# A change to a kernel

A Trainium2 kernel in Tile. Each change is traced through the code before it is run; then its result is given, and at the end why.

## The inputs

From the reference program:

~~~python
D_MODEL = 1024
BATCH = 1
SEQ = 256
DEPTH = 2
GRID_W = 64
CTX_LEN = 256
GLA_HEADS = 4
GLA_DK = 64
GLA_DV = 128
GLA_RANK = 16
GLA_TAU = 16.0
GLA_CHUNK = 64
GQA_HEADS = 8
GQA_KV_HEADS = 2
GQA_HD = 64
Q_BLOCK = 128
ROPE_THETA = 10000.0
SSD_HEADS = 12
SSD_HD = 64
SSD_GROUPS = 2
SSD_HPG = SSD_HEADS // SSD_GROUPS
SSD_STATE = 128
SSD_CONV = 5
SSD_CHUNK = 64
FNET_GROUPS = 4
FNET_GC = 64
N_EXPERTS = 16
N_EXPERT_GROUPS = 4
EXPERTS_PER_GROUP = N_EXPERTS // N_EXPERT_GROUPS
TOP_K = 2
D_EXPERT = 768
MOE_BLOCK = 256
GLA_QK = GLA_HEADS * GLA_DK
GLA_V = GLA_HEADS * GLA_DV
GQA_Q = GQA_HEADS * GQA_HD
GQA_KV = GQA_KV_HEADS * GQA_HD
EVEN_SPLITS = (GLA_QK, GLA_QK, GLA_V, GLA_V, GLA_RANK, GLA_RANK, GQA_Q, GQA_KV, GQA_KV)
EVEN_IN = sum(EVEN_SPLITS)
EVEN_OUT = GLA_V + GQA_Q
SSD_INNER = SSD_HEADS * SSD_HD
SSD_BC = SSD_GROUPS * SSD_STATE
SSD_CONV_CH = SSD_INNER + 2 * SSD_BC
FNET_W = FNET_GROUPS * FNET_GC
ODD_IN = sum(ODD_SPLITS)
ODD_OUT = SSD_INNER + FNET_W
~~~

The reference program's inputs, by name, type and shape:

~~~text
x: float32 [1, 256, 1024]
c: float32 [1, 1024]
ctx: float32 [1, 256, 1024]
c_ctx: float32 [1024]
ada_w: float32 [2, 1024, 6144]
ada_b: float32 [2, 6144]
ln_g: float32 [2, 2, 1024]
ln_b: float32 [2, 2, 1024]
ev_w_in: float32 [1, 1024, 2336]
ev_w_o: float32 [1, 1024, 1024]
gla_w_decay: float32 [1, 2, 16, 256]
gla_b_decay: float32 [1, 2, 256]
gla_norm_g: float32 [1, 128]
gqa_q_norm_g: float32 [1, 64]
gqa_k_norm_g: float32 [1, 64]
od_w_in: float32 [1, 1024, 2328]
od_w_o: float32 [1, 1024, 1024]
ssd_conv_w: float32 [1, 5, 1280]
ssd_conv_b: float32 [1, 1280]
ssd_dt_bias: float32 [1, 2, 12]
ssd_a_log: float32 [1, 2, 12]
ssd_d: float32 [1, 12]
ssd_norm_g: float32 [1, 768]
fnet_norm_g: float32 [1, 256]
router_w: float32 [1024, 16]
router_b: float32 [16]
exp_w_gate: float32 [2, 16, 1024, 768]
exp_w_up: float32 [2, 16, 1024, 768]
exp_w_down: float32 [2, 16, 768, 1024]
~~~

## The kernel

This version passes the check below. Parts that the changes do not touch are left out, as marked.

~~~python
import math
import numpy as np
import concourse.bass as bass
import concourse.tile as tile
from concourse import bacc, bass_utils, mybir
F32 = mybir.dt.float32
F32R = mybir.dt.float32r
BF16 = mybir.dt.bfloat16
I32 = mybir.dt.int32
U8 = mybir.dt.uint8
AF = mybir.ActivationFunctionType
OP = mybir.AluOpType
# ... lines 13 to 16 left out
PSUM = bass.MemoryType.PSUM
D = 1024
KT = 8
TC = 256
T = 512
NL = 2
ALPHA = (2.0 * NL) ** 0.25
EPS = 1e-6
# ... lines 25 to 32 stand in the diff
CONST = {}
def _cols(table, group, specs):
    off = 0
    for n, w in specs:
        table[n] = (group, off, w)
        off += w
    return off
NSMALL, NCONST = {}, {}
for _g, _v in {
    '': [('c2', 256), ('adab', 96), ('lng', 32), ('lnb', 32), ('rw', 256), ('rb', 16)],
    'A': [('bdec', 4), ('wdec', 512), ('glag', 1), ('qng', 1), ('kng', 1)],
# ... lines 44 to 46 left out
for _g, _v in {
    '': [('ident', 128), ('ones', 128), ('tokid', 4), ('sum4', 16), ('iota', 512), ('tri', 128), ('upper', 16), ('thr', 4)],
    'A': [('bd64', 128), ('rot', 128), ('cos', 256), ('sin', 256), ('reset', 512), ('mf', 64), ('mb', 64)],
# ... lines 50 to 52 left out
def _fm(v):
    return np.ascontiguousarray(np.moveaxis(v.reshape(v.shape[:-1] + (-1, 128)), -1, 0)).reshape(128, -1)
def _constants():
# ... lines 56 to 76 left out
    put('cos', np.tile(np.cos(ang), (2, 1)))
    put('sin', np.tile(np.sin(ang), (2, 1)))
# ... lines 79 to 101 left out
    rs = np.zeros((128, 1024))
# ... lines 103 to 109 left out
def host_layout(a):
# ... lines 111 to 127 left out
    for di in range(2):
# ... lines 129 to 131 left out
    put('qng', np.tile(a['gqa_q_norm_g'][0], 2)[:, None])
    put('kng', np.tile(a['gqa_k_norm_g'][0], 2)[:, None])
# ... lines 134 to 139 left out
    for n, src in (('dtb', 'ssd_dt_bias'), ('alog', 'ssd_a_log')):
# ... lines 141 to 151 left out
    o['ada'] = f(w[:, :, :15].reshape(NL, 3, 5, 3, 128, 1024).transpose(0, 1, 2, 4, 3, 5)).reshape(NL, 3, 5, 128, RING)
# ... lines 153 to 161 left out
    o['evw'] = chunks(a['ev_w_in'][0], EV_GROUPS)
    wo = a['ev_w_o'][0].copy()
    wo[512:] = wo[512:][QPERM]
    o['evo'] = chunks(wo, WO_GROUPS)
    o['odw'] = chunks(a['od_w_in'][0], OD_GROUPS)
    o['odo'] = chunks(a['od_w_o'][0], WO_GROUPS)
# ... lines 168 to 170 left out
    dn = a['exp_w_down'].reshape(NL, NE, 4, 2, 3, 32, D).transpose(0, 1, 3, 2, 5, 4, 6)
    o['ed'] = f(dn).reshape(NL, NE, 2, 128, RING)
    return o
def _r(s, n):
    return np.arange(s, s + n)
_S = np.concatenate([[0], np.cumsum((256, 256, 512, 512, 16, 16, 512, 128, 128))])
# ... lines 177 to 187 stand in the diff
    np.r_[_r(2048, 24), _r(1536, 256)],
    np.r_[_r(1792, 256), _r(768, 128)],
    _r(896, 384),
    np.r_[_r(1280, 256), _r(0, 128)],
    _r(128, 384),
    np.r_[_r(512, 256), _r(2072, 128)],
    _r(2200, 128),
]
WO_GROUPS = [_r(0, 384), _r(384, 384), _r(768, 256)]
class Chunks:
    def __init__(self, core, src, groups):
        self.core, self.src, self.groups, self.got = core, src, groups, {}
    def __getitem__(self, i):
        if i not in self.got:
            off, n = KT * sum(len(g) for g in self.groups[:i]), KT * len(self.groups[i])
            s = self.core.slots.pop(0)
            t = self.core.chunks[s][:, :n]
            self.core.nc.sync.dma_start(t, self.src[:, off:off + n])
            self.got[i] = (s, t.rearrange('p (k c) -> p k c', k=KT))
        return self.got[i][1]
    def drop(self, *idx):
# ... lines 209 to 214 stand in the diff
    def tile(self, shape, dt, tag=None, bufs=1, name=None):
        n = math.prod(shape[1:])
        t = self.t[:, self.used:self.used + n]
        self.used += n
        return t if len(shape) == 2 else t.rearrange('p (a b) -> p a b', b=shape[2])
class Core:
    def __init__(self, tc, I, O, dbg=None, stop=None):
        self.tc, self.nc, self.I, self.O = tc, tc.nc, I, O
# ... lines 223 to 229 left out
    def S(self, n):
        g, o, w = SMALL[n]
        return self.sm[g][:, o:o + w]
    def C(self, n):
        g, o, w = CONST[n]
        return self.cn[g][:, o:o + w]
    def load_params(self, pool, g):
        s = pool.tile([128, NSMALL[g]], F32, name='small' + g)
        self.nc.sync.dma_start(s, self.I['small' + g])
        c = pool.tile([128, NCONST[g]], F32, name='const' + g)
        self.nc.sync.dma_start(c, self.I['const' + g])
        self.sm[g], self.cn[g] = s, c
    def area(self, tag, shape):
        o, n = 4096 * 'boax'.index(tag), math.prod(shape[1:])
        t = self.big[:, o:o + n]
        return t if len(shape) == 2 else t.rearrange('p (a b) -> p a b', b=shape[2]) if len(shape) == 3 else \
            t.rearrange('p (a b c) -> p a b c', b=shape[2], c=shape[3])
    def ps(self, name, tag='a'):
        return self.psp.tile([128, 512], F32, tag=tag, bufs={'pj': 2, 'a': 2, 'b': 4}[tag], name=name)
    def act(self, out, x, func, **kw):
        a = self.nc.scalar.activation(out, x, func, **kw)
        if self.table is not None:
            self.tc.add_manual_dep(a.ins, self.table.ins.name, NOSYNC)
            self.table = None
        self.last_act = a
        return a
# ... lines 256 to 260 left out
    def wload(self, src, n):
# ... lines 262 to 265 left out
        if i in self.held:
            self.tc.add_manual_dep(d.ins, self.gate.name, SYNC)
            self.held.discard(i)
        return t
    def mm(self, out, lhsT, rhs, start=True, stop=True):
        i = self.nc.tensor.matmul(out, lhsT, rhs, start=start, stop=stop, skip_group_check=True)
        if self.pin:
            self.tc.keep_in_program_order(i)
    def tr(self, out, x):
        i = self.nc.tensor.transpose(out, x, self.C('ident'))
        if self.pin:
            self.tc.keep_in_program_order(i)
    def run(self):
        tc, nc = self.tc, self.nc
        with tc.tile_pool(name='const', bufs=1) as cp, tc.tile_pool(name='dram', bufs=1, space=bass.MemoryType.DRAM) as self.dram, \
                tc.tile_pool(name='psum', bufs=8, space=PSUM) as self.psp:
            self.cp = cp
            self.big = cp.tile([128, 4 * 4096], F32, name='big')
            mem = cp.tile([128, R1 * RING], F32, name='ring')
            ring1 = [mem[:, i * RING:(i + 1) * RING] for i in range(R1)]
            self.ring1, self.rest = list(range(R1)), list(range(R1, R1 + R2 + max(R3)))
            self.chunks, self.slots = ring1 + [None] * len(self.rest), list(self.ring1)
            self.sm, self.cn = {}, {}
            self.load_params(cp, '')
            self.eps = cp.tile([128, 1], F32, name='eps')
# ... lines 291 to 293 left out
            self.silu(c2, c2, self.area('b', [128, 256]))
            self.sT = c2.rearrange('p (k t) -> p k t', t=32)
            mods = [cp.tile([128, 3, 16, 2], F32, name=f'mods{l}') for l in range(NL)]
            self.mraw = mods
            self.mods = [m.rearrange('p r (h k) t -> p (r h) k t', h=2) for m in mods]
            self.layer0()
# ... lines 300 to 318 stand in the diff
            if k % 2:
                nc.sync.dma_start(self.O['out'][:, k - 1:k + 1], self.acc[:, 1, k - 1:k + 1])
    def silu(self, out, x, t):
        self.act(t, x, AF.Exp, scale=-1.0)
        self.act(t, t, AF.Ln, bias=1.0)
        self.act(t, t, AF.Exp, scale=-1.0)
        self.nc.vector.tensor_tensor(out, t, x, op=OP.mult)
    def ada(self, l, r, tag='pj'):
        nc, mods = self.nc, self.mraw[l]
        adab = self.S('adab')[:, 48 * l + 16 * r:48 * l + 16 * r + 16]
        pa = self.ps(f'ada{l}_{r}', tag)
        for unit in range(16):
            k, s = divmod(unit, 2)
            if unit % 3 == 0:
                c = unit // 3
                ch = self.wload(self.I['ada'][l, r, c], RING) if c < 5 else \
                    self.wload(self.I['adat'][l, r], 1024)
            for jj in range(2):
                j = 2 * s + jj
                o = (unit % 3) * 1024 + jj * 512
                self.mm(pa[32 * j:32 * j + 32], self.sT[:, k], ch[:, o:o + 512], start=k == 0, stop=k == KT - 1)
        row = self.tp.tile([128, 512], F32, tag='newton', bufs=2, name=f'adarow{l}_{r}')
        nc.scalar.copy(row, pa)
        pt = self.ps(f'adat{l}_{r}', tag)
        for g in range(4):
            self.tr(pt[:, g * 128:(g + 1) * 128], row[:, g * 128:(g + 1) * 128])
        nc.vector.tensor_tensor(
            mods[:, r].rearrange('p (j g) t -> p j g t', g=4),
            pt.rearrange('p (g j x) -> p j g x', g=4, j=4)[:, :, :, 0:2],
            adab.rearrange('p (j g) -> p j g', g=4).unsqueeze(3).broadcast_to([128, 4, 4, 2]),
            op=OP.add)
        if r == 0:
            nc.vector.tensor_scalar(mods[:, 0, 8:16], mods[:, 0, 8:16], 1.0, None, op0=OP.add)
        if r == 2:
            nc.vector.tensor_scalar(mods[:, 2, 0:8], mods[:, 2, 0:8], 1.0, None, op0=OP.add)
# ... lines 354 to 372 stand in the diff
        for h in range(2):
            nc.gpsimd.tensor_scalar(acc[:, h], acc[:, h], ALPHA, None, op0=OP.mult)
        with tc.tile_pool(name='lists0', bufs=1) as self.pm:
            self.open_slots(0)
            with tc.tile_pool(name='lnA', bufs=1) as lp:
                self.out_proj(0, self.I['evo'], [oT[:, i] for i in range(8)], (0, 1), self.pool_mem(lp))
            self.moe(0)
    def out_proj(self, l, src, oT, streams, mem, base=0):
        nc = self.nc
        W = Chunks(self, src, WO_GROUPS)
        vT = self.area('a', [128, KT, T])
        self.vT = vT
        g, b = self.lnp(l, 0)
        for h in streams:
            ts = slice(h * TC, h * TC + TC)
            for f in range(KT):
                p = self.ps(f'zo{l}{h}{f}', 'pj')
                for k in range(KT):
                    self.mm(p[:, :TC], W[f // 3][:, k, (f % 3) * 128:(f % 3) * 128 + 128], oT[k][:, ts.start - base:ts.stop - base],
                            start=k == 0, stop=k == KT - 1)
# ... lines 393 to 399 stand in the diff
                self.store(l, 1)
        W.drop(0, 1, 2)
        self.dump(f'vT{l}', vT.rearrange('p k t -> p (k t)'))
    def apply(self, out, cf, h, keep):
        nc = self.nc
        ts = slice(h * TC, h * TC + TC)
        for f in range(KT):
            if f % 2 and h == 1:
                nc.vector.tensor_scalar(out[:, f, ts], self.acc[:, h, f], cf[:, 0, f:f + 1], cf[:, 1, f:f + 1], op0=OP.mult, op1=OP.add)
            else:
                self.act(out[:, f, ts], self.acc[:, h, f], AF.Identity, scale=cf[:, 0, f:f + 1], bias=cf[:, 1, f:f + 1])
        if keep:
            for f in range(KT):
                nc.gpsimd.tensor_scalar(self.acc[:, h, f], self.acc[:, h, f], cf[:, 2, f:f + 1], cf[:, 3, f:f + 1],
# ... lines 414 to 417 left out
    def affine(self, g, b, l, ms, mo, h, name):
        nc = self.nc
        c = self.cp.tile([128, 4, KT], F32, tag='aff', bufs=4, name='aff' + name)
        s = self.mods[l][:, ms, :, h]
        nc.vector.tensor_tensor(c[:, 0], g, s, op=OP.mult)
        nc.vector.tensor_tensor(c[:, 1], b, s, op=OP.mult)
        nc.vector.tensor_tensor(c[:, 1], c[:, 1], self.mods[l][:, mo, :, h], op=OP.add)
# ... lines 425 to 470 stand in the diff
        oT = self.area('o', [128, 8, T])
# ... lines 472 to 524 stand in the diff
        self.act(out, out, AF.Exp, scale=-0.5)
        if t is None:
            t = self.tp.tile([128, T], F32, tag='newton', bufs=2, name='newton')[:, :out.shape[-1]]
        nc.vector.scalar_tensor_tensor(t, x, EPS / scale, out, op0=OP.add, op1=OP.mult)
# ... lines 529 to 544 stand in the diff
        if di == 0:
            nc.vector.tensor_tensor_scan(cs, self.C('reset'), mn, 0.0, op0=OP.mult, op1=OP.add)
        else:
            nc.vector.tensor_tensor_scan(cs[:, ::-1], self.C('reset'), mn[:, ::-1], 0.0, op0=OP.mult, op1=OP.add)
        return cs
    def gla_masks(self):
        nc, pa = self.nc, self.pa
        self.m8 = pa.tile([128, 2, 64], U8, name='m8')
        nc.vector.tensor_copy(self.m8[:, 0], self.C('mf'))
        nc.vector.tensor_copy(self.m8[:, 1], self.C('mb'))
# ... lines 555 to 589 stand in the diff
                    hs = slice(hh * 64, hh * 64 + 64)
                    self.mm(att[hh][cp * 64:cp * 64 + 64, pr * 64:pr * 64 + 64],
                            ke[hs, n * 64:n * 64 + 64], qe[hs, n * 64:n * 64 + 64])
            for hh in range(2):
                nc.vector.copy_predicated(self.af[hh][:, di], self.m8[:, di].unsqueeze(1).broadcast_to([128, 4, 64]),
                                          att[hh][:, :TC].rearrange('p (n l) -> p n l', l=64))
# ... lines 596 to 604 stand in the diff
                    for cp in range(2):
                        c_ = slice(cp * 64, cp * 64 + 64)
# ... lines 607 to 663 stand in the diff
            for j in range(2):
                qs = slice(strm * TC + j * 128, strm * TC + j * 128 + 128)
                sc = [self.ps(f'sc{i}{strm}{j}{c}', 'b') for c in range(2)]
                for c in range(2):
                    c_ = slice(c * 64, c * 64 + 64)
                    self.mm(sc[c][:, :nk], q[c_, qs], k[c_, :nk])
                for c in range(2):
                    mx = pt.tile([128, 3], F32, tag='mx', bufs=6, name=f'mx{i}{strm}{j}{c}')
                    nc.vector.tensor_reduce(mx[:, 0:1], sc[c][:, :nk], axis=AX.X, op=OP.max)
                    nc.vector.tensor_scalar(mx[:, 0:1], mx[:, 0:1], -0.125, None, op0=OP.mult)
                    pp = pt.tile([128, T], F32, tag='ta', bufs=8, name=f'pp{i}{strm}{j}{c}')
                    self.act(pp[:, :nk], sc[c][:, :nk], AF.Exp, bias=mx[:, 0:1], scale=0.125, accum_out=mx[:, 1:2])
# ... lines 676 to 679 left out
            for c in range(2):
                x = pt.tile([128, 4, TC], F32, tag='PT', bufs=2, name=f'PT{i}{strm}{c}')
                for b2 in range(nb // 2):
                    tp = self.ps(f'tp{i}{strm}{c}{b2}', 'b')
                    for b in range(2):
                        for j in range(2):
                            self.tr(tp[:, (b * 2 + j) * 128:(b * 2 + j + 1) * 128],
                                    P[j, c][:, (2 * b2 + b) * 128:(2 * b2 + b + 1) * 128])
                    eng = nc.scalar.copy if c else nc.vector.tensor_copy
                    eng(x[:, 2 * b2:2 * b2 + 2], tp.rearrange('p (b q) -> p b q', b=2))
                PT[c] = x
            po = self.ps(f'po{i}{strm}', 'b')
# ... lines 692 to 694 left out
            nc.vector.tensor_copy(oT[:, strm * TC:(strm + 1) * TC], po[:, :TC])
    def layer1(self):
        nc, tc = self.nc, self.tc
        with tc.tile_pool(name='mixB', bufs=1) as self.pa, tc.tile_pool(name='mixBt', bufs=1) as self.pt, \
                tc.tile_pool(name='rowB', bufs=1) as self.tp:
# ... lines 700 to 706 stand in the diff
            self.open_slots(1)
            with tc.tile_pool(name='lnB', bufs=1) as lp:
                self.out_proj(1, self.I['odo'], [oT[:, i] for i in range(8)], (1,), self.pool_mem(lp), TC)
            self.moe(1)
    def odd_mixer(self, uT):
        nc, pa, pt = self.nc, self.pa, self.pt
        lat = slice(TC, T)
        W = Chunks(self, self.I['odw'], OD_GROUPS)
        xb = self.area('o', [128, 8, T])
        bt = self.area('b', [128, 16, TC])
        cs, zs, oT = bt[:, 0:2], bt[:, 2:8], bt[:, 8:16]
        def proj(c, o, name, ts=slice(0, T), halves=False):
            p = self.ps(name, 'pj')
            n = ts.stop - ts.start
            m = 2 if halves else 1
            for h in range(m):
                hs = slice(h * n // m, (h + 1) * n // m)
# ... lines 724 to 729 stand in the diff
                self.mm(lp[32 * j:32 * j + 32], W[0][:, 2 * j + kk, 0:32], uT[:, 2 * j + kk], start=kk == 0, stop=kk == 1)
        lr = pt.tile([128, T], F32, tag='t', bufs=3, name='dtl')
        nc.vector.tensor_copy(lr, lp)
        tabs = self.dt_tables(lr)
        wb = self.S('convw').rearrange('p (t j) -> p t j', j=5)
        def conv(p, dst, t, n):
            p3, d3 = (v.rearrange('p (s l) -> p s l', l=TC) for v in (p, dst))
            self.act(dst, p, AF.Identity, scale=wb[:, t, 2:3], bias=self.S('convb')[:, t:t + 1])
            for j in (0, 1, 3, 4):
                s = j - 2
                o, i = (slice(-s, TC), slice(0, TC + s)) if s < 0 else (slice(0, TC - s), slice(s, TC))
                nc.vector.scalar_tensor_tensor(d3[:, :, o], p3[:, :, i], wb[:, t, j:j + 1], d3[:, :, o], op0=OP.mult, op1=OP.add)
            e = pt.tile([128, T], F32, tag='t', bufs=3, name=f'ce{t}')
            self.silu(dst, dst, e[:, :n])
        bsrc = [(0, 24), (0, 152)]
        for t in range(2):
            conv(proj(*bsrc[t], f'px{6 + t}', halves=True), xb[:, 6 + t], 6 + t, T)
        W.drop(0)
        for t in range(2):
            conv(proj(1, t * 128, f'pc{t}', lat), cs[:, t], 8 + t, TC)
        xsrc = [(1, 256), (2, 0), (2, 128), (2, 256), (3, 0), (3, 128)]
        for t in range(6):
            conv(proj(*xsrc[t], f'px{t}'), xb[:, t], t, T)
        W.drop(1, 2)
        xt = pa.tile([128, 4, 1024], F32, name='xt')
        for c in range(2):
            for b in range(4):
                p = self.ps(f'xt{b}{c}', 'b')
                for t in range(4):
                    self.tr(p[:, t * 128:(t + 1) * 128], xb[:, 4 * c + t, b * 128:(b + 1) * 128])
                (nc.scalar.copy if b % 2 else nc.vector.tensor_copy)(xt[:, b, c * 512:(c + 1) * 512], p)
        self.ada(1, 2)
        HS = self.ssd_states(xt, tabs)
        self.ssd_heads(xb, xt, cs, HS, tabs, oT)
        for i in range(6):
            c, o = [(3, 256), (4, 0), (4, 128), (4, 256), (5, 0), (5, 128)][i]
# ... lines 766 to 778 stand in the diff
    def dt_tables(self, lr):
        nc, pa, pt = self.nc, self.pa, self.pt
        zp = self.ps('dtz')
        self.mm(zp[:64], self.C('selsum'), lr)
        R = slice(0, 64)
        free = self.acc[:, 0].rearrange('p k t -> p (k t)')
        tabs = iter(range(4))
        def t(n):
            i = next(tabs)
            return free[R, i * T:(i + 1) * T]
# ... lines 789 to 791 left out
        self.act(e, zp[R], AF.Abs, bias=b)
        self.act(e, e, AF.Exp, scale=-1.0)
        self.act(e, e, AF.Ln, bias=1.0)
        nc.vector.tensor_scalar(dt, zp[R], b, 0.0, op0=OP.add, op1=OP.max)
        nc.vector.tensor_tensor(dt, dt, e, op=OP.add)
        na = pa.tile([64, 1], F32, name='na')
        self.act(na, self.S('alog')[R], AF.Exp)
        nc.vector.tensor_scalar(a, dt, na, -1.0, op0=OP.mult, op1=OP.mult)
        ms = self.C('resetB')
        for d, (o, m) in enumerate(((cum, ms[:, :T]), (suf, ms[:, T:]))):
            for g in range(2):
                r = slice(32 * g, 32 * g + 32)
# ... lines 804 to 809 left out
        tp = self.ps('dtt')
        tab = pa.tile([128, 8, 64], F32, name='tab')
        for j, (src, blk) in enumerate([(suf, 0), (suf, 1), (suf, 2), (suf, 3), (cum, 2), (cum, 3), (dt, 2), (dt, 3)]):
# ... lines 813 to 822 left out
        dec = pa.tile([128, 64], F32, name='dec')
        nc.vector.tensor_copy(dec, dp[:, :64])
        return cum, tab, dec
    def ssd_states(self, xt, tabs):
        nc, pa, pt = self.nc, self.pa, self.pt
        cum, tab, dec = tabs
        HS = []
        for d in range(2):
            hs = pa.tile([128, 2, 768], F32, name=f'hs{d}')
# ... lines 832 to 852 left out
    def ssd_heads(self, xb, xt, cs, HS, tabs, oT):
        nc, pa, pt = self.nc, self.pa, self.pt
        cum, tab, dec = tabs
# ... lines 856 to 867 left out
        for i in range(6):
            g = i // 3
            Y, Z, EP = self.ps(f'Y{i}', 'b'), self.ps(f'Z{i}', 'b'), self.ps(f'EP{i}', 'b')
            for hh in range(2):
# ... lines 872 to 884 left out
                hs = slice(hh * 64, hh * 64 + 64)
# ... lines 886 to 901 left out
    def ssd_norm(self, zs, oT):
        nc, pt = self.nc, self.pt
        for i in range(6):
            nc.vector.tensor_tensor(oT[:, i], oT[:, i], zs[:, i], op=OP.mult)
        for g in range(2):
            ms = self.ps(f'gs{g}')
            for j in range(3):
                sq = pt.tile([128, T], F32, tag='t', bufs=3, name=f'ysq{g}{j}')
                self.act(sq[:, :TC], oT[:, 3 * g + j], AF.Square)
                self.mm(ms[:, :TC], self.C('ones'), sq[:, :TC], start=j == 0, stop=j == 2)
            rs = pt.tile([128, TC], F32, tag='rs', bufs=2, name=f'yrs{g}')
# ... lines 913 to 916 left out
    def fnet(self, fp, oT):
        nc, pa, pt = self.nc, self.pa, self.pt
        sq = pt.tile([128, T], F32, tag='t', bufs=3, name='fsq')
        self.act(sq, fp, AF.Square)
        ms = pa.tile([128, 8], F32, name='fms')
        nc.vector.tensor_reduce(ms, sq.rearrange('p (g c) -> p g c', c=64), axis=AX.X, op=OP.add)
        rs = pa.tile([128, 8], F32, name='frs')
# ... lines 924 to 931 left out
        for ct in range(2):
# ... lines 933 to 935 left out
            pq = pt.tile([128, T], F32, tag='t', bufs=3, name=f'fpq{ct}')
# ... lines 937 to 947 left out
            p = self.ps(f'lp{l}{a}', 'pj')
# ... lines 949 to 956 left out
    def route(self, l, lg, nb):
        nc, pm, rp = self.nc, self.pm, self.rp
        def t(n, w=NE, dt=F32):
            return (pm if n == 'pos' else rp).tile([128, nb, w], dt, tag='r_' + n, bufs=1, name=f'r_{n}{l}')
# ... lines 961 to 963 left out
        ones, tri = self.sums[:, 0:128], self.sums[:, 128:256]
        nc.vector.tensor_copy(ones, self.C('ones'))
# ... lines 966 to 969 left out
        self.act(s, lg3, AF.Exp, scale=-1.0)
# ... lines 971 to 977 left out
        nc.vector.tensor_tensor(g4, s4.unsqueeze(3).broadcast_to([128, ng, 4, 4]), s4.unsqueeze(2).broadcast_to([128, ng, 4, 4]), op=OP.is_ge)
        nc.vector.tensor_tensor(ge, ge, self.C('upper').unsqueeze(1).broadcast_to([128, ng, 16]), op=OP.mult)
        gate = t('lost')
# ... lines 981 to 1001 left out
        nc.vector.tensor_tensor(gate, s, oh, op=OP.mult)
        nc.vector.tensor_reduce(sm[:, :, 0], gate, axis=AX.X, op=OP.add)
        nc.vector.reciprocal(sm, sm)
        nc.vector.tensor_tensor(gate, gate, sm.broadcast_to([128, nb, NE]), op=OP.mult)
# ... lines 1006 to 1020 left out
    def counts(self, l, count):
        nc, pm, rp = self.nc, self.pm, self.rp
# ... lines 1023 to 1038 left out
    def moe(self, l):
# ... lines 1040 to 1043 left out
        with tc.tile_pool(name=f'moe{l}', bufs=1) as pm:
# ... lines 1045 to 1081 left out
    def experts(self, l, nb, pm, rows, xg, zero, pos, number, aux):
# ... lines 1083 to 1097 left out
        def lists(nm, n, e0, pos, aux):
# ... lines 1099 to 1121 left out
            tg = pm.tile([128, 2, n, 2], F32, tag=f'tg{n}', bufs=bufs, name=f'tg{l}{nm}')
# ... lines 1123 to 1137 left out
        def gather(idx, i, S, e=None):
# ... lines 1139 to 1147 left out
        def features(nm, G, rv, xe, parts=(0, 1)):
# ... lines 1149 to 1203 left out
                p = self.ps(f'gu{l}{nm}{t}', 'pj' if m or t < 2 else 'b')
# ... lines 1205 to 1212 left out
                p = [self.ps(f'gu{l}{nm}{t}', 'pj') for t in range(2)]
# ... lines 1214 to 1277 left out
        for e in range(NE):
# ... lines 1279 to 1285 left out
            W = load_gu(e)
# ... lines 1287 to 1348 left out
~~~

## The check

Each version is built for the chip and then run in the instruction-level simulator with its race detector on. The run must end, and the outputs must be finite and agree with the reference within bounds. A version can fail by a data race, a semaphore race, a deadlock, NaN or inf, wrong values, a read of memory that it has not written, or a refusal by the build. The simulator fills memory that was never written with NaN and refuses most reads of bytes that still belong to an earlier tile. Tile gives a tile its slot at its first write; tiles of one tag take their slots in the order in which the code first writes them, while other ready work may be reordered; a deadlock over slots is found when the kernel is built. The race detector takes semaphore waits and drains, with what follows from them, as order. Queue order serves between TensorE's matmuls and transposes, except in the row-tile case below; on another engine it does not order a compute instruction's write after an earlier compute instruction's read, whatever the distance. It also counts as data races, when nothing orders them, two engines on one PSUM bank and 32-partition quadrant, reads included; two matmuls from different row tiles of one tiling mode into one bank and quadrant; and two Pool instructions in which different Q7 cores both read or both write the same 16 partitions, the cores being counted from each operand's start partition. A wait on an engine's compute instruction covers its earlier compute instructions. Most reads of SBUF or PSUM bytes last written under another tensor's name are refused, padding included.

## Change 1, to the kernel above

~~~diff
--- before.py
+++ after.py
@@ -25,8 +25,9 @@
 NE = 16
 DE = 768
 RING = 3072
+WMAX = 2560
 NONE = 1024.0
-R1, R2, R3 = 5, 4, (1, 3)
+R1, R2, R3 = 3, 4, (3, 5)
 EARLY = (1, 0)
 AREA_SLOTS = ((0, 3072, 6144, 9216), (4096, 1024, 7168, 10240))
 SMALL = {}
@@ -177,11 +178,13 @@
 _gq = _S[6] + QPERM
 EV_GROUPS = [
     np.r_[_r(_S[4], 32), _r(_S[0], 256)],
-    np.r_[_r(_S[1], 256), _r(_S[7], 128)],
-    np.r_[_r(_S[2], 256), _r(_S[8], 128)],
-    np.r_[_r(_S[2] + 256, 256), _gq[:128]],
-    _gq[128:],
-    _r(_S[3], 384),
+    _r(_S[1], 256),
+    _r(_S[2], 320),
+    np.r_[_r(_S[2] + 320, 192), _r(_S[8], 128)],
+    np.r_[_r(_S[7], 128), _gq[:128]],
+    _gq[128:384],
+    np.r_[_gq[384:], _r(_S[3], 128)],
+    _r(_S[3] + 128, 256),
     _r(_S[3] + 384, 128),
 ]
 OD_GROUPS = [
@@ -209,6 +212,10 @@
         for i in idx:
             self.core.slots.append(self.got[i][0])
             self.got[i] = None
+def together(gens):
+    gens = list(gens)
+    while gens:
+        gens = [g for g in gens if next(g, gens) is not gens]
 class Scratch:
     def __init__(self, t):
         self.t, self.used = t, 0
@@ -300,19 +307,19 @@
             if self.stop == 'moe0':
                 return
             self.act_table(LNEXP)
-            for h in range(2):
-                self.enter1(h)
+            together(self.enter1(h) for h in range(2))
             self.layer1()
             self.act_table(LNEXP)
             self.finish()
     def enter1(self, h):
         g, b = self.lnp(0, 1)
         cf = self.affine(g, b, 1, 1, 0, h, f'u1{h}')
-        self.normalize(self.acc[:, h], f'e{h}', self.area_mem(h))
+        yield from self.normalize(self.acc[:, h], f'e{h}', self.area_mem(h), 'ab'[h])
         self.apply(self.area('a', [128, KT, T]), cf, h, h == 1)
+        yield
     def finish(self):
         nc = self.nc
-        self.normalize(self.acc[:, 1], 'fin', self.area_mem(1))
+        together([self.normalize(self.acc[:, 1], 'fin', self.area_mem(1))])
         g, b = self.lnp(1, 1)
         for k in range(KT):
             nc.vector.tensor_scalar(self.acc[:, 1, k], self.acc[:, 1, k], g[:, k:k + 1], b[:, k:k + 1], op0=OP.mult, op1=OP.add)
@@ -354,19 +361,20 @@
     def layer0(self):
         nc, tc = self.nc, self.tc
         m = self.mods[0]
-        with tc.tile_pool(name='mixA', bufs=1) as self.pa, tc.tile_pool(name='mixAt', bufs=1) as self.pt, \
-                tc.tile_pool(name='rowA', bufs=1) as self.tp:
+        with tc.tile_pool(name='mixA', bufs=1) as self.pa, tc.tile_pool(name='rowA', bufs=1) as self.tp:
             uT = self.area('x', [128, KT, T])
+            self.ada(0, 0)
             for h in range(2):
                 nc.sync.dma_start(uT[:, :, h * TC:(h + 1) * TC], self.I['xT'][:, h])
-            self.ada(0, 0)
+            W = Chunks(self, self.I['evw'], EV_GROUPS)
+            W[0]
             self.load_params(self.pa, 'A')
-            for k in range(KT):
-                for h in range(2):
-                    nc.vector.tensor_scalar(uT[:, k, h * TC:(h + 1) * TC], uT[:, k, h * TC:(h + 1) * TC],
-                                            m[:, 1, k, h:h + 1], m[:, 0, k, h:h + 1], op0=OP.mult, op1=OP.add)
+            with tc.tile_pool(name='mixA1', bufs=1) as self.p1:
+                u = self.parts(uT, m)
+                oT, kv = self.even_mixer(uT, u, W)
             self.dump('uT', uT.rearrange('p k t -> p (k t)'))
-            oT = self.even_mixer(uT)
+            with tc.tile_pool(name='mixA2', bufs=1) as self.pt:
+                self.attention(oT, *kv)
             self.dump('oT', oT.rearrange('p k t -> p (k t)'))
         self.acc = acc = self.area('x', [128, 2, KT, TC])
         nc.sync.dma_start(acc, self.I['xT'])
@@ -393,7 +401,7 @@
                 nc.vector.scalar_tensor_tensor(self.acc[:, h, f], p[:, :TC], self.mods[l][:, 2, f, h:h + 1],
                                                self.acc[:, h, f], op0=OP.mult, op1=OP.add)
             cf = self.affine(g, b, l, 4, 3, h, f'v{l}{h}')
-            self.normalize(self.acc[:, h], f'm{l}{h}', mem)
+            together([self.normalize(self.acc[:, h], f'm{l}{h}', mem)])
             self.apply(vT, cf, h, True)
             if h == 0:
                 self.store(l, 0)
@@ -425,46 +433,71 @@
         nc.vector.tensor_scalar(c[:, 2], g, ALPHA, None, op0=OP.mult)
         nc.vector.tensor_scalar(c[:, 3], b, ALPHA, None, op0=OP.mult)
         return c
-    def normalize(self, x, name, mem):
+    def normalize(self, x, name, mem, tag='a'):
         nc = self.nc
         def colsum(src, nm):
-            p = self.ps(nm + 'p')
+            p = self.ps(nm + 'p', tag)
             for kk in range(2):
                 for j in range(4):
                     self.mm(p[32 * j:32 * j + 32, :TC], self.C('ones')[:, 0:32], src[:, 2 * j + kk], start=kk == 0, stop=kk == 1)
             s = mem('s', TC)
+            yield
             nc.vector.tensor_scalar(s, p[:, :TC], 1.0 / (32 * D), None, op0=OP.mult)
-            q = self.ps(nm + 'q')
+            q = self.ps(nm + 'q', tag)
             self.mm(q[:, :TC], self.C('ones'), s)
             return q[:, :TC]
-        mean = colsum(x, name + 'mean')
+        mean = yield from colsum(x, name + 'mean')
+        yield
         sq = mem('sq', KT * TC).rearrange('p (k t) -> p k t', k=KT)
         for k in range(0, KT, 2):
             nc.vector.tensor_tensor(x[:, k:k + 2], x[:, k:k + 2], mean.unsqueeze(1).broadcast_to([128, 2, TC]), op=OP.subtract)
             self.act(sq[:, k:k + 2], x[:, k:k + 2], AF.Square)
-        var = colsum(sq, name + 'var')
+        yield
+        var = yield from colsum(sq, name + 'var')
         rs = mem('rs', TC)
+        yield
         self.rstd(rs, var, t=mem('nt', TC))
+        yield
         for k in range(0, KT, 2):
             nc.vector.tensor_tensor(x[:, k:k + 2], x[:, k:k + 2], rs.unsqueeze(1).broadcast_to([128, 2, TC]), op=OP.mult)
     def pool_mem(self, pool):
         return lambda n, w: pool.tile([128, w], F32, tag='ln' + n, bufs=2, name='ln' + n)
     def area_mem(self, h):
-        at = {'sq': 0, 's': 2048 + 1024 * h, 'rs': 2304 + 1024 * h, 'nt': 2560 + 1024 * h}
-        return lambda n, w: self.area('b', [128, 4096])[:, at[n]:at[n] + w]
-    def even_mixer(self, uT):
-        nc, pa, pt = self.nc, self.pa, self.pt
-        W = Chunks(self, self.I['evw'], EV_GROUPS)
-        def proj(c, o, name):
+        at = {'sq': 2048 * h, 's': 4096 + 1024 * h, 'rs': 4352 + 1024 * h, 'nt': 4608 + 1024 * h}
+        return lambda n, w: self.big[:, at[n]:at[n] + w]
+    def parts(self, uT, m):
+        nc = self.nc
+        uh, ul = (self.p1.tile([128, KT, T], F32R, name=n) for n in ('uh', 'ul'))
+        for k in range(KT):
+            nc.vector.tensor_scalar(uT[:, k, :TC], uT[:, k, :TC], m[:, 1, k, 0:1], m[:, 0, k, 0:1], op0=OP.mult, op1=OP.add)
+            self.act(uT[:, k, TC:], uT[:, k, TC:], AF.Identity, scale=m[:, 1, k, 1:2], bias=m[:, 0, k, 1:2])
+            self.act(uh[:, k], uT[:, k], AF.Copy)
+            nc.vector.tensor_tensor(ul[:, k], uT[:, k], uh[:, k].bitcast(F32), op=OP.subtract)
+        return uh, ul
+    def split(self, W, i, o=0):
+        w = W[i].shape[2] - o
+        h, l = (self.p1.tile([128, WMAX], F32R, tag=t, bufs=2, name=f'{t}{i}')[:, :KT * w].rearrange('p (k c) -> p k c', k=KT) for t in ('wh', 'wl'))
+        self.act(h, W[i][:, :, o:], AF.Copy)
+        self.nc.vector.tensor_tensor(l, W[i][:, :, o:], h.bitcast(F32), op=OP.subtract)
+        W.drop(i)
+        return h, l
+    def mm3(self, out, a, b, start=True):
+        n = 0
+        for x, y in ((0, 0), (1, 0), (0, 1)):
+            for k in range(KT):
+                self.mm(out, a[x][k], b[y][k], start=start and n == 0, stop=n == 3 * KT - 1)
+                n += 1
+    def even_mixer(self, uT, u, W):
+        nc, pa, p1 = self.nc, self.pa, self.p1
+        def proj(wp, o, name):
             p = self.ps(name, 'pj')
-            for k in range(KT):
-                self.mm(p, W[c][:, k, o:o + 128], uT[:, k], start=k == 0, stop=k == KT - 1)
+            self.mm3(p, [[w[:, k, o:o + 128] for k in range(KT)] for w in wp], [[x[:, k] for k in range(KT)] for x in u])
             return p
         lp = self.ps('lr', 'pj')
         for kk in range(2):
             for j in range(4):
                 self.mm(lp[32 * j:32 * j + 32], W[0][:, 2 * j + kk, 0:32], uT[:, 2 * j + kk], start=kk == 0, stop=kk == 1)
-        lr = pa.tile([128, T], F32, name='lr')
+        lr = p1.tile([128, T], F32, name='lr')
         nc.vector.tensor_copy(lr, lp)
         qkv = self.area('a', [128, 8, T])
         q, k_, v = qkv[:, 0:2], qkv[:, 2:4], qkv[:, 4:8]
@@ -472,53 +505,73 @@
         gl = self.area('b', [128, 8, T])
         self.cum, self.gl = gl[:, 0:4], gl[:, 4:8]
         gv = pa.tile([128, 4, 128], F32, name='gv')
-        self.gla_masks()
+        gk = pa.tile([128, T], F32, name='gk')
+        w0 = self.split(W, 0, 32)
         dec = {}
         for i in range(2):
             for di in range(2):
                 dec[di, i] = self.gla_decay(lr, di, i)
+        w1 = self.split(W, 1)
         for i in range(2):
-            p = proj(0, 32 + i * 128, f'pq{i}')
+            p = proj(w0, i * 128, f'pq{i}')
             self.act(q[:, i], p, AF.Copy, scale=0.125)
-        W.drop(0)
+        w2 = self.split(W, 2)
         for i in range(2):
-            p = proj(1, i * 128, f'pk{i}')
+            p = proj(w1, i * 128, f'pk{i}')
             nc.scalar.copy(k_[:, i], p)
-        for b in range(4):
-            p = self.ps(f'pv{b}', 'pj')
-            for c in range(2):
-                for k in range(KT):
-                    self.mm(p[:, c * 256:(c + 1) * 256], uT[:, k, b * 128:(b + 1) * 128], W[2 + c][:, k, 0:256],
-                            start=k == 0, stop=k == KT - 1)
-            nc.scalar.copy(v[:, b], p)
-        gk = self.qk_norm(proj(1, 256, 'pgk'), self.S('kng'), 'gk')
-        p = self.ps('pgv', 'pj')
-        for b in range(4):
-            for k in range(KT):
-                self.mm(p[:, b * 128:(b + 1) * 128], uT[:, k, b * 128:(b + 1) * 128], W[2][:, k, 256:384],
-                        start=k == 0, stop=k == KT - 1)
-        nc.vector.tensor_copy(gv, p.rearrange('p (b c) -> p b c', b=4))
-        gq = self.qk_norm(proj(3, 256, 'pgq0'), self.S('qng'), 'gq0')
-        W.drop(1, 2, 3)
-        for i in range(2):
-            self.gla(i, q, k_, v, dec, oT)
-        for i in range(4):
-            p = proj(5, i * 128, f'pr{i}') if i < 3 else proj(6, 0, 'pr3')
-            e = pt.tile([128, T], F32, tag='tr', name=f're{i}')
-            self.silu(e, p, e)
-            nc.vector.tensor_tensor(oT[:, i], oT[:, i], e, op=OP.mult)
-        W.drop(5, 6)
-        self.ada(0, 1, 'b')
-        for i in range(4):
-            if i:
-                gq = self.qk_norm(proj(4, (i - 1) * 128, f'pgq{i}'), self.S('qng'), f'gq{i}')
-            self.attend(gq, gk, gv, oT[:, 4 + i], i)
-            if i == 0:
-                self.ada(0, 2, 'a')
-            if i == 2:
-                self.ada(1, 0, 'a')
-        W.drop(4)
-        return oT
+        self.gla_masks()
+        w3 = self.split(W, 3)
+        for c, w in enumerate((w2, w3)):
+            for b in range(4):
+                p = self.ps(f'pv{b}{c}', 'pj')
+                self.mm3(p[:, :320], [[x[:, k, b * 128:(b + 1) * 128] for k in range(KT)] for x in u],
+                         [[x[:, k] for k in range(KT)] for x in w])
+                if c == 0:
+                    nc.scalar.copy(v[:, b, 0:320], p[:, :320])
+                else:
+                    nc.scalar.copy(v[:, b, 320:], p[:, :192])
+                    nc.vector.tensor_copy(gv[:, b], p[:, 192:320])
+            if c == 0:
+                w4 = self.split(W, 4)
+        w5 = self.split(W, 5)
+        mem = self.area('x', [128, 8, T])
+        def gq(i, w, o):
+            self.qk_norm(proj(w, o, f'pgq{i}'), self.S('qng'), oT[:, 4 + i], oT[:, 3 - i % 2], f'gq{i}')
+        def gate(i, w, o):
+            p = proj(w, o, f'pr{i}')
+            self.silu(mem[:, i], p, mem[:, i])
+        def gated(i):
+            nc.vector.tensor_tensor(oT[:, i], oT[:, i], mem[:, i], op=OP.mult)
+        S0 = self.gla_states(0, q, k_, v, dec, mem)
+        self.qk_norm(proj(w4, 0, 'pgk'), self.S('kng'), gk, oT[:, 2], 'gk')
+        gq(0, w4, 128)
+        self.gla_heads(0, S0, v, oT, mem)
+        w6 = self.split(W, 6)
+        gq(1, w5, 0)
+        gq(2, w5, 128)
+        S1 = self.gla_states(1, q, k_, v, dec, mem)
+        w7 = self.split(W, 7)
+        gq(3, w6, 0)
+        gate(0, w6, 128)
+        gated(0)
+        w8 = self.split(W, 8)
+        gate(1, w7, 0)
+        gated(1)
+        self.gla_heads(1, S1, v, oT, mem)
+        gate(2, w7, 128)
+        gate(3, w8, 0)
+        gated(2)
+        gated(3)
+        return oT, (gk, gv)
+    def attention(self, oT, gk, gv):
+        self.ada(0, 1, 'a')
+        for strm in range(2):
+            for i in range(4):
+                self.attend(oT[:, 4 + i], gk, gv, oT[:, 4 + i], i, strm)
+                if strm == 0 and i == 2:
+                    self.ada(0, 2, 'a')
+                if strm == 1 and i == 1:
+                    self.ada(1, 0, 'a')
     def rstd(self, out, x, scale=1.0, t=None):
         nc = self.nc
         self.act(out, x, AF.Ln, bias=self.eps, scale=scale)
@@ -529,16 +582,15 @@
         nc.vector.scalar_tensor_tensor(t, t, -0.5 * scale, out, op0=OP.mult, op1=OP.mult)
         nc.vector.scalar_tensor_tensor(out, t, 1.5, out, op0=OP.add, op1=OP.mult)
     def gla_decay(self, lr, di, i):
-        nc, pt = self.nc, self.pt
+        nc = self.nc
         z = self.ps(f'z{di}{i}')
         o = di * 256 + i * 128
         self.mm(z, self.S('wdec')[:, o:o + 128], lr)
         b = self.S('bdec')[:, di * 2 + i:di * 2 + i + 1]
-        e = pt.tile([128, T], F32, tag='tg', bufs=6, name=f'ze{di}{i}')
+        e, mn = (self.gl[:, 2 * di + j] for j in range(2))
         self.act(e, z, AF.Abs, bias=b)
         self.act(e, e, AF.Exp, scale=-1.0)
         self.act(e, e, AF.Ln, bias=1.0)
-        mn = pt.tile([128, T], F32, tag='tg', bufs=6, name=f'zm{di}{i}')
         nc.vector.tensor_scalar(mn, z, b, 0.0, op0=OP.add, op1=OP.min)
         nc.vector.tensor_tensor(mn, mn, e, op=OP.subtract)
         cs = self.cum[:, di * 2 + i]
@@ -555,35 +607,29 @@
         self.af = [self.gl[:, hh].rearrange('p (d n l) -> p d n l', d=2, l=64) for hh in range(2)]
         self.abd = [self.gl[:, 2 + hh].rearrange('p (n c l) -> p n c l', n=4, l=64) for hh in range(2)]
         nc.gpsimd.memset(self.gl, 0.0)
-    def gla(self, i, q, k_, v, dec, oT):
-        nc, pt = self.nc, self.pt
+    def gla_states(self, i, q, k_, v, dec, mem):
+        nc, p1 = self.nc, self.p1
         IS = 1.0 / 16.0
-        S, QI = {}, {}
+        S = {}
         for di in range(2):
             cs = dec[di, i]
             c3 = cs.rearrange('p (n l) -> p n l', l=64)
             mid, end = (31, 63) if di == 0 else (32, 0)
-            def t(nm, tag='tg', bufs=6):
-                return pt.tile([128, T], F32, tag=tag, bufs=bufs, name=f'{nm}{di}{i}')
-            d1 = t('d1')
-            nc.vector.tensor_tensor(d1.rearrange('p (n l) -> p n l', l=64), c3,
+            qe, ke, kd = (mem[:, 3 * di + j] for j in range(3))
+            nc.vector.tensor_tensor(qe.rearrange('p (n l) -> p n l', l=64), c3,
                                     c3[:, :, mid:mid + 1].broadcast_to([128, 8, 64]), op=OP.subtract)
-            qe, ke = t('qe'), t('ke')
-            self.act(qe, d1, AF.Exp, scale=IS)
+            self.act(ke, qe, AF.Exp, scale=-IS)
+            self.act(qe, qe, AF.Exp, scale=IS)
             nc.vector.tensor_tensor(qe, qe, q[:, i], op=OP.mult)
-            self.act(ke, d1, AF.Exp, scale=-IS)
             nc.vector.tensor_tensor(ke, ke, k_[:, i], op=OP.mult)
-            d2 = t('d2')
-            nc.vector.tensor_tensor(d2.rearrange('p (n l) -> p n l', l=64), c3[:, :, end:end + 1].broadcast_to([128, 8, 64]),
+            nc.vector.tensor_tensor(kd.rearrange('p (n l) -> p n l', l=64), c3[:, :, end:end + 1].broadcast_to([128, 8, 64]),
                                     c3, op=OP.subtract)
-            kd = t('kd')
-            self.act(kd, d2, AF.Exp, scale=IS)
+            self.act(kd, kd, AF.Exp, scale=IS)
             nc.vector.tensor_tensor(kd, kd, k_[:, i], op=OP.mult)
             self.act(cs, cs, AF.Exp, scale=IS)
-            qi = t('qi', f'qi{di}', 1)
-            nc.vector.tensor_tensor(qi, cs, q[:, i], op=OP.mult)
-            QI[di] = qi
-            att = [self.ps(f'att{i}{di}{hh}') for hh in range(2)]
+            dk = p1.tile([128, 8], F32, tag=f'dk{di}', name=f'dk{di}{i}')
+            nc.vector.tensor_copy(dk, c3[:, :, end])
+            att = [self.ps(f'att{i}{di}{hh}', 'b') for hh in range(2)]
             for n in range(8):
                 cp, pr = n % 2, n // 2
                 for hh in range(2):
@@ -596,9 +642,9 @@
             kp = self.ps(f'kp{di}{i}')
             for pr in range(4):
                 self.tr(kp[:, pr * 128:(pr + 1) * 128], kd[:, pr * 128:(pr + 1) * 128])
-            kT = pt.tile([128, 4, 128], F32, tag='tg', bufs=6, name=f'kT{di}{i}')
-            nc.scalar.copy(kT, kp.rearrange('p (a b) -> p a b', a=4))
-            dsp = [self.ps(f'ds{di}{i}{cp}') for cp in range(2)]
+            nc.scalar.copy(kd, kp)
+            kT = kd.rearrange('p (a b) -> p a b', a=4)
+            dsp = [self.ps(f'ds{di}{i}{cp}', 'b') for cp in range(2)]
             for pr in range(4):
                 for hh in range(2):
                     h = 2 * i + hh
@@ -607,57 +653,54 @@
                         self.mm(dsp[cp][hh * 64:hh * 64 + 64, pr * 128:(pr + 1) * 128],
                                 kT[c_, pr, hh * 64:hh * 64 + 64], v[c_, pr, h * 128:(h + 1) * 128])
             seq = list(range(8)) if di == 0 else [3, 2, 1, 0, 7, 6, 5, 4]
-            s = pt.tile([128, 8, 128], F32, tag=f'S{di}', name=f'S{di}{i}')
+            s = p1.tile([128, 8, 128], F32, tag=f'S{di}', name=f'S{di}{i}')
             for a, b in zip(seq[:-1], seq[1:]):
                 d_ = dsp[a % 2][:, (a // 2) * 128:(a // 2) * 128 + 128]
                 if a == seq[0]:
                     nc.vector.tensor_copy(s[:, b], d_)
                 else:
-                    nc.vector.scalar_tensor_tensor(s[:, b], s[:, a], cs[:, a * 64 + end:a * 64 + end + 1], d_,
-                                                   op0=OP.mult, op1=OP.add)
-            S[di] = (s, seq[0])
+                    nc.vector.scalar_tensor_tensor(s[:, b], s[:, a], dk[:, a:a + 1], d_, op0=OP.mult, op1=OP.add)
+            nc.vector.tensor_tensor(cs, cs, q[:, i], op=OP.mult)
+            S[di] = (s, seq[0], cs)
+        return S
+    def gla_heads(self, i, S, v, oT, mem):
+        nc = self.nc
         for hh in range(2):
             h, hs = 2 * i + hh, slice(hh * 64, hh * 64 + 64)
             for cp in range(2):
                 c_ = slice(cp * 64, cp * 64 + 64)
                 nc.vector.tensor_tensor(self.abd[hh][c_, :, cp], self.af[hh][c_, 0], self.af[hh][c_, 1], op=OP.add)
-            o = self.ps(f'o{h}')
+            o = self.ps(f'o{h}', 'b')
             for pr in range(4):
                 self.mm(o[:, pr * 128:(pr + 1) * 128], v[:, pr, h * 128:(h + 1) * 128],
                         self.abd[hh][:, pr].rearrange('p a b -> p (a b)'), start=pr == 0, stop=False)
             for n in range(8):
                 ns = slice(n * 64, n * 64 + 64)
                 for di in range(2):
-                    s, first = S[di]
+                    s, first, qi = S[di]
                     if n != first:
-                        self.mm(o[:, ns], s[hs, n], QI[di][hs, ns], start=False, stop=di == 1 or n == 3)
-            sq = pt.tile([128, T], F32, tag='tg', bufs=6, name=f'osq{h}')
-            self.act(sq, o, AF.Square)
+                        self.mm(o[:, ns], s[hs, n], qi[hs, ns], start=False, stop=di == 1 or n == 3)
+            rs = mem[:, 6 + hh]
+            self.act(rs, o, AF.Square)
             pm = self.ps(f'om{h}')
-            self.mm(pm, self.C('ones'), sq)
-            rs = pt.tile([128, T], F32, tag='tg', bufs=6, name=f'ors{h}')
+            self.mm(pm, self.C('ones'), rs)
             self.rstd(rs, pm, 1.0 / 128)
             nc.vector.scalar_tensor_tensor(oT[:, h], o, self.S('glag'), rs, op0=OP.mult, op1=OP.mult)
-    def qk_norm(self, p, g, name):
+    def qk_norm(self, p, g, o, rs, name):
+        nc = self.nc
+        self.act(o, p, AF.Square)
+        ms = self.ps(name + 'ms')
+        self.mm(ms, self.C('bd64'), o)
+        self.rstd(rs, ms)
+        nc.vector.scalar_tensor_tensor(o, p, g, rs, op0=OP.mult, op1=OP.mult)
+        rp = self.ps(name + 'rot')
+        self.mm(rp[:, :TC], self.C('rot'), o[:, TC:])
+        nc.vector.tensor_tensor(rs[:, :TC], rp[:, :TC], self.C('sin'), op=OP.mult)
+        nc.vector.tensor_tensor(o[:, TC:], o[:, TC:], self.C('cos'), op=OP.mult)
+        nc.vector.tensor_tensor(o[:, TC:], o[:, TC:], rs[:, :TC], op=OP.add)
+    def attend(self, q, k, v, oT, i, strm):
         nc, pt = self.nc, self.pt
-        sq = pt.tile([128, T], F32, tag='ta', bufs=8, name=name + 'sq')
-        self.act(sq, p, AF.Square)
-        ms = self.ps(name + 'ms', 'b')
-        self.mm(ms, self.C('bd64'), sq)
-        rs = pt.tile([128, T], F32, tag='ta', bufs=8, name=name + 'rs')
-        self.rstd(rs, ms)
-        o = self.pa.tile([128, T], F32, name='gk') if name == 'gk' else pt.tile([128, T], F32, tag='ta', bufs=8, name=name)
-        nc.vector.scalar_tensor_tensor(o, p, g, rs, op0=OP.mult, op1=OP.mult)
-        rp = self.ps(name + 'rot', 'b')
-        self.mm(rp[:, :TC], self.C('rot'), o[:, TC:])
-        rt = pt.tile([128, T], F32, tag='ta', bufs=8, name=name + 'rt')[:, :TC]
-        nc.vector.tensor_tensor(rt, rp[:, :TC], self.C('sin'), op=OP.mult)
-        nc.vector.tensor_tensor(o[:, TC:], o[:, TC:], self.C('cos'), op=OP.mult)
-        nc.vector.tensor_tensor(o[:, TC:], o[:, TC:], rt, op=OP.add)
-        return o
-    def attend(self, q, k, v, oT, i):
-        nc, pt = self.nc, self.pt
-        for strm in range(2):
+        if True:
             nk = T if strm else TC
             nb = nk // 128
             P = {}
@@ -700,7 +743,6 @@
             self.load_params(self.pa, 'B')
             uT = self.area('a', [128, KT, T])
             self.dump('uT1', uT.rearrange('p k t -> p (k t)'))
-            self.ada(1, 1)
             oT = self.odd_mixer(uT)
             self.dump('oT1', oT.rearrange('p k t -> p (k t)'))
         with tc.tile_pool(name='lists1', bufs=1) as self.pm:
@@ -724,6 +766,8 @@
                 for k in range(KT):
                     self.mm(p[:, hs], W[c][:, k, o:o + 128], uT[:, k, ts][:, hs], start=k == 0 and h == 0, stop=k == KT - 1)
             return p[:, :n]
+        for c in range(3):
+            W[c]
         lp = self.ps('dtp')
         for kk in range(2):
             for j in range(4):
@@ -766,13 +810,15 @@
             p = proj(c, o, f'pz{i}', lat)
             e = pt.tile([128, T], F32, tag='t', bufs=3, name=f'ze{i}')
             self.silu(zs[:, i], p, e[:, :TC])
+            if i in (0, 3):
+                W.drop(c)
         fp = self.ps('pf', 'pj')
         for j in range(2):
             for c, (w, o) in enumerate(((5, 256), (6, 0))):
                 for k in range(KT):
                     self.mm(fp[:, j * 256 + c * 128:j * 256 + c * 128 + 128], uT[:, k, TC + j * 128:TC + j * 128 + 128], W[w][:, k, o:o + 128],
                             start=k == 0, stop=k == KT - 1)
-        W.drop(3, 4, 5, 6)
+        W.drop(5, 6)
         self.fnet(fp, oT)
         self.ssd_norm(zs, oT)
         return oT
~~~

### Trace

**Step 1, the hunks in order.**
- Constants: `WMAX = 2560`; `R1, R2, R3` goes from 5, 4, (1, 3) to 3, 4, (3, 5).
- `EV_GROUPS`: nine groups instead of seven.
- `together` is new. `enter1`, `finish` and `out_proj` drive `normalize` as a generator.
- `layer0`: pools `mixA`, `rowA`, `mixA1`, `mixA2`; `ada(0, 0)` is issued earlier and `W[0]` is loaded early.
- `normalize` and `area_mem`: PSUM tag argument, new offsets in `big`.
- `parts`, `split`, `mm3`: F32R high and low halves.
- `even_mixer` and `attention`: new order, scratch in areas 'x' and 'o'.
- `gla_decay`, `gla_states`, `gla_heads`, `qk_norm`, `attend`: area scratch replaces `pt` tiles, and some PSUM tags become 'b'.
- `layer1`: `self.ada(1, 1)` is removed.
- `odd_mixer`: `W[0..2]` are prefetched, with earlier drops of 3 and 4.

**Step 2, groups and slots.** The widths are 288, 256, 320, 320, 256, 256, 256, 256, 128. They sum to 2336, which equals `_S[9]`. The widest chunk is 8·320 = 2560 elements, within RING 3072. `split(W, 0, 32)` leaves 8·256 = 2048, and chunks 2 and 3 need exactly `WMAX`. v is 512..831 and 832..1023; the gate is 1024..1151, 1152..1407 and 1408..1535; each column appears once. Each `split` ends in `W.drop(i)`, so even-layer use never holds more than one chunk after `W[0]`. Three ring slots cover that.

**Step 3, do the two `wh`/`wl` buffers deadlock?** w2 takes w0's slot after `pq`. w3 takes w1's after `pk`. w4 takes w2's after the `c == 0` loop, and w5 takes w3's after the `c == 1` loop. w6 takes w4's after `gq(0)`, w7 takes w5's after `gq(2)`, and w8 takes w6's after `gate(0)`. Every last reader precedes the next first write in the code, so no cycle arises.

**Step 4, space in layer 0, in bytes.**
- Constant pool: big 65536, ring 36864, small '' 2752, const '' 3744, eps 32, mods 768, aff 512, together 110208.
- `mixA`: small A 2080, const A 5632, gv and gk 4096, m8 128, giving 122144.
- `newton`: 4096, giving 126240.
- `mixA1`: uh and ul 32768, wh and wl 4·10240 = 40960, lr 2048, dk 64, S0 and S1 8192, together 84032.
- Total: 210272, against about 208 KiB = 212992 on the Trainium skill's SBUF page. It fits by about 2,500 among the printed tiles. Lines 223 to 229 and 291 to 293 are left out.
- For the experts, 3+4+3 = 10 and 3+4+5 = 12 slots equal the former totals.

**Step 5, operands.** ScalarE writes `uh` and `h` in F32R, and VectorE writes `ul` and `l`; both are in SBUF. `mm3` runs 24 matmuls with start only at n = 0 and stop at n = 23, into 512, 320 or 128-wide regions of one bank. For `pv`, p[:, :320] fits a bank, v gets 320 + 192 = 512 columns, and gv gets columns 192..319. This is sound.

**Step 6, is scratch overwritten too soon?**
- `mem` is area 'x', formerly uT. The last printed readers of uT are the `lr` matmuls and `parts`, both earlier.
- `gla_states` uses mem 0 to 5 and `gla_heads` mem 6 and 7. `gate(0)` writes mem 0 after `S1`.
- `qk_norm` uses oT 2 or 3 as `rs`, finished before `gla_heads(1)` writes them. oT 0 and 1 come from `gla_heads(0)` before `gated`.
- `gla_decay` uses gl 4 to 7, and `gla_masks` clears that afterwards.
- `ke` reads `qe` before the in-place Exp. `dk` is copied before `cs` is multiplied by q, and the scan over chunks uses `dk`.
- All of these are ordered by tile accesses.

**Step 7, attention in place.** For `strm` 0, `attend` reads q columns 0..255 and `po` overwrites oT columns 0..255 after both j passes. `strm` 1 reads 256..511, still intact. K comes from gk, so the loss of q columns 0..255 hurts nothing.

**Step 8, the generators.** `next(g, gens) is not gens` drops exhausted generators. `area_mem` gives sq 0..2047 and 2048..4095, and s, rs, nt at 4096..4863 and 5120..5887. acc lies at 12288 and the output at 8192, so the halves are disjoint. PSUM tags 'a' and 'b' keep the two streams apart. For tag 'a', the second `p` waits on the first `p`, and the second `q` waits on `mean`, whose readers come earlier. It closes.

**Step 9, odd-layer slots.** Prefetch takes three slots, `drop(0)` frees one, and `W[3]` takes it. `drop(1, 2)` then frees two for `ada(1, 2)`. Lines 262 to 265 of `wload` are left out. `W[4]`, `W[5]` and `W[6]` each find a free slot after the drops at i = 0 and i = 3.

**Step 10, who writes `mods[1]` once `self.ada(1, 1)` is gone?** `ada` writes `mods[:, r]`, sixteen columns per r. Through `'p r (h k) t -> p (r h) k t'`, r = 0 is rows 0 and 1, r = 1 is rows 2 and 3, r = 2 is rows 4 and 5. The printed calls after the change are (0, 0), (0, 1), (0, 2), (1, 0) and (1, 2). Before it there were six, one for each pair; no added line calls (1, 1).

The readers remain. In `out_proj(1, ...)`, h = 1: `self.mods[l][:, 2, f, h:h + 1]` is the per-partition scalar of `scalar_tensor_tensor`, the first trip being f = 0, address `mods1[:, 2, 0, 1]`. Later, `affine(g, b, l, 4, 3, ...)` reads row 3. Nothing printed writes either row. The r = 0 and r = 2 increments touch `mods[:, 0, 8:16]` and `mods[:, 2, 0:8]` of the raw layout, which are rows 1 and 4.

`mods1` is a constant-pool tile with `bufs=1` and its own name, so no earlier tile's values lie there. Its slot exists from `ada(1, 0)`, so the build has no printed reason to stop. The read meets NaN fill, which would flow into acc[:, 1] and the output.

**Step 11, weighing.** Steps 2 to 9 show no failure in the printed lines; the tightest is the space in step 4. Step 10 is certain on every schedule unless an unseen line calls `ada(1, 1)`, which would have made the removed call a duplicate. The forecast is a read of the never-written rows 2 and 3 of `mods1` in the second layer's output projection. The same event could be reported as a NaN, but the unwritten read comes first.

Verdict before the run: it reads memory that it has not written, or goes out of bounds (chance of passing: 5 in 100).

### Result

The version read memory that it had not written, or went out of bounds.

~~~text
RuntimeError: Attempt to read data for sbuf tensor mods1_77 (id: 12) accessed memory that's uninitialized
~~~

## Trying a fix

Step 10 found this fault: `mods1_77` is the `mods1` tile, whose rows 2 and 3 lost their only writer when the change deleted `self.ada(1, 1)` from `layer1`. Restoring it before `odd_mixer` fills both rows while all three ring slots are free, ahead of the `W` prefetch.

~~~diff
--- before.py
+++ after.py
@@ -744,4 +744,5 @@
             uT = self.area('a', [128, KT, T])
             self.dump('uT1', uT.rearrange('p k t -> p (k t)'))
+            self.ada(1, 1)
             oT = self.odd_mixer(uT)
             self.dump('oT1', oT.rearrange('p k t -> p (k t)'))
~~~

All six pairs of layer and r are then issued, so rows 2 and 3 of `mods1` are written before `out_proj(1, ...)` and `affine` read them. No new tile tag appears, since `ada(1, 2)` already uses `newton` in `rowB`. The call likely passes through three ring slots instead of five, as `wload` is partly left out. A value error or race that the unwritten read had hidden remains the main risk, but the slot counts look sound. Chance of passing: 88 in 100.

The patched version passed the check.

The run confirms that restoring `self.ada(1, 1)` cures the fault: the values are computed again, with no order added for its own sake. It gives up only the change's deletion of that line. "all three ring slots are free" rests on left-out lines of `moe` and `wload`; the pass does not prove it. The patched version was not run on a chip.

## Why change 1 failed

The deciding rule, that a version can fail by a read of memory that it has not written, comes from the check; that the writer is missing comes from the code. Before the change, the call ahead of `odd_mixer` filled these rows before `out_proj(1, ...)` read them. A chip would be harmed too (not run): the gate and shift would be whatever bytes lay in SBUF, since no code computes them.

The trace in hindsight. Step 10 decided it, by listing the `ada` pairs against the rows that are read. Step 1 is too broad in "area scratch replaces `pt` tiles": `attend` still takes `mx`, `pp` and `PT` from `pt`, and `S0` and `S1` come from the pool `mixA1`. Step 5 is false in "512, 320 or 128-wide regions": `mm3` is called on `p` of 512 columns and on `p[:, :320]`, and never on a 128-wide output. Step 2 is too broad in "even-layer use never holds more than one chunk after `W[0]`": this holds for `even_mixer`, but `out_proj(0, ...)` takes all three `WO_GROUPS` chunks and drops them only at its end. Step 6 says the last printed readers of uT are "the `lr` matmuls and `parts`", yet `self.dump('uT', ...)` stands after `even_mixer`; the body of `dump` is left out. The space total of 210272 bytes recounts, but leaves out the unprinted lines, and step 9 rests on the unprinted part of `wload`. The failing message names the tile but not the rows; the pass of the patched version, which only restores the call, bears out that the missing rows were the fault. It also shows that the rest of the change, including the code after that read, passes the check.

To carry over. When a change moves or deletes calls that each fill one slice of a table, list the (layer, slice) pairs still called and map every remaining read of the table to one of them, through the view it uses.
